# A change to a kernel

A Trainium2 kernel in Tile. Each change is traced through the code before it is run; then its result is given, and at the end why.

## The inputs

From the reference program:

~~~python
D_MODEL = 1024
BATCH = 1
SEQ = 1024
DEPTH = 1
DEC_BATCH = 8
DEC_SEQ = 1
PAST_LEN = 4096
PAGE_SIZE = 128
N_HEADS = 8
N_KV_HEADS = 2
HEAD_DIM = 64
ATTN_WIDTH = N_HEADS * HEAD_DIM
KV_WIDTH = N_KV_HEADS * HEAD_DIM
IDX_HEADS = 4
IDX_DIM = 64
TOPK_MAX = 256
Q_BLOCK = 128
GDN_HEADS = 4
GDN_DK = 128
GDN_DV = 128
GDN_KW = GDN_HEADS * GDN_DK
GDN_VW = GDN_HEADS * GDN_DV
CONV_W = 4
CONV_DIM = 2 * GDN_KW + GDN_VW
GDN_CHUNK = 64
MIX_WIDTH = ATTN_WIDTH + GDN_VW
MEM_LEN = 256
MEM_HEADS = 4
MEM_HEAD_DIM = 64
MEM_WIDTH = MEM_HEADS * MEM_HEAD_DIM
D_FF = -(-8 * D_MODEL // (3 * 256)) * 256
IN_SPLITS = (ATTN_WIDTH, KV_WIDTH, KV_WIDTH, IDX_HEADS * IDX_DIM, IDX_DIM, IDX_HEADS,
             GDN_KW, GDN_KW, GDN_VW, GDN_VW, GDN_HEADS, GDN_HEADS)
SPLIT_POINTS = tuple(int(s) for s in np.cumsum(IN_SPLITS)[:-1])
IN_WIDTH = int(sum(IN_SPLITS))
kernel_name = 'hybrid_dsa_gdn_decoder_step'
F32 = jnp.float32
~~~

The reference program's inputs, by name, type and shape:

~~~text
x_prompt: float32 [1, 1024, 1024]
x_sample: float32 [8, 1, 1024]
mem_prompt: float32 [1, 256, 1024]
cache_k: float32 [1, 320, 128, 2, 64]
cache_v: float32 [1, 320, 128, 2, 64]
cache_kidx: float32 [1, 320, 128, 64]
page_table: int32 [8, 32]
state_conv: float32 [1, 8, 3, 1536]
state_ssm: float32 [1, 8, 4, 128, 128]
cache_mem_k: float32 [1, 8, 256, 4, 64]
cache_mem_v: float32 [1, 8, 256, 4, 64]
attn_norm_g: float32 [1, 1024]
w_in: float32 [1, 1024, 3148]
q_norm_g: float32 [1, 64]
k_norm_g: float32 [1, 64]
conv_w: float32 [1, 4, 1536]
a_log: float32 [1, 4]
dt_bias: float32 [1, 4]
gdn_norm_g: float32 [1, 128]
w_out: float32 [1, 1024, 1024]
xattn_norm_g: float32 [1, 1024]
mem_norm_g: float32 [1, 1024]
w_mq: float32 [1, 1024, 256]
w_mk: float32 [1, 1024, 256]
w_mv: float32 [1, 1024, 256]
mq_norm_g: float32 [1, 64]
mk_norm_g: float32 [1, 64]
w_mo: float32 [1, 256, 1024]
ffn_norm_g: float32 [1, 1024]
w_gate: float32 [1, 1024, 2816]
w_up: float32 [1, 1024, 2816]
w_down: float32 [1, 2816, 1024]
~~~

## The kernel

This version passes the check below. Parts that the changes do not touch are left out, as marked.

~~~python
from itertools import chain, cycle
import concourse.bass as bass
import concourse.tile as tile
from concourse import mybir
F32 = mybir.dt.float32
FR = mybir.dt.float32r
BF = mybir.dt.bfloat16
I32 = mybir.dt.int32
U16 = mybir.dt.uint16
I16 = mybir.dt.int16
AF = mybir.ActivationFunctionType
OP = mybir.AluOpType
AX = mybir.AxisListType
PSUM = bass.MemoryType.PSUM
DRAM = bass.MemoryType.DRAM
D = 1024
T = 1024
NS = 8
NT = T + NS
KD = D // 128
GROUPS = ((0, 384), (384, 384), (768, 264))
GROUPS2 = ((0, 512), (512, 256), (768, 264))
HN = 512
UW = 1040
EPS = 1e-6
BIG = 1e30
C_QI, C_KI, C_GAB = 768, 1024, 3140
C_Q, C_K, C_V = 0, 512, 640
C_GQ, C_GK, C_GV, C_GZ = 1092, 1604, 2116, 2628
def f32(ap):
    return ap.bitcast(F32)
class Kernel:
    def __init__(self, tc, ins, outs):
        self.tc, self.nc, self.i, self.o = tc, tc.nc, ins, outs
        self.side, self.G = [], GROUPS
        self.set, self.set_users, self.bw = None, [], 512
    def mm(self, out, lhsT, rhs, start, stop):
        return self.nc.tensor.matmul(out, lhsT, rhs, start=start, stop=stop)
    def tr(self, out, in_, p):
        return self.nc.tensor.transpose(out, in_, self.ident[:p, :p])
    def unit(self, name, shape=None, dt=F32):
        return self.u.tile(shape or [128, UW], dt, name=name, tag="u")
    def ft(self, name, shape=None, dt=F32):
        return self.fp.tile(shape or [128, 388], dt, name=name, tag="f")
    def bt(self, name, shape=None):
        return self.hp.tile(shape or [128, self.bw], F32, name=name, tag="b", bufs=self.nB)
    def ht(self, name, shape=None, dt=F32):
        return self.hp.tile(shape or [128, 512], dt, name=name, tag="h")
    def bank(self, tag, name):
        if tag in ("ma", "mb"):
            return self.halves[:, 1 if tag == "mb" else 0]
        return self.ps.tile([128, 512], F32, name=name, tag=tag, bufs=self.nb[tag])
    def run(self, *threads):
        live = [[g, r, 0.0, u] for g, r, u in threads]
        while live:
# ... lines 56 to 66 left out
    def drain(self):
        for t in self.side:
            for _ in t[0]:
                pass
        self.side = []
    def table(self, ins, name):
        order = mybir.DependencyInfo(mybir.DependencyClass.NoSync, mybir.DependencyReason.DATA)
        dep = lambda a, b: self.tc.add_manual_dep(a.ins, b.ins.name, order, reason="activation tables")
        if name != self.set:
            pre = self.nc.scalar.preload_act_table_set(name)
            for u in self.set_users:
                dep(pre, u)
            self.set, self.set_pre, self.set_users = name, pre, []
        dep(ins, self.set_pre)
        self.set_users.append(ins)
    def exp(self, out, in_, **kw):
        self.table(self.nc.scalar.activation(out, in_, AF.Exp, **kw), "natural_log_exp_and_others")
    def ln(self, out, in_, **kw):
        self.table(self.nc.scalar.activation(out, in_, AF.Ln, **kw), "natural_log_exp_and_others")
    def silu(self, out, in_):
        self.table(self.nc.scalar.activation(out, in_, AF.Silu), "silu_and_others")
    def load_w(self, src, kt, n):
        raw = self.raw_w(kt, n)
        self.nc.sync.dma_start(raw, src.rearrange("(k p) c -> p k c", p=128))
        return self.split_w(raw)
    def raw_w(self, kt, n):
        return self.wp.tile([128, kt, n], F32, name="raw", tag="raw", bufs=2)
    def split_w(self, raw):
        shape = list(raw.shape)
        wh = self.wp.tile(shape, FR, name="wh", tag="wh", bufs=2)
        wl = self.wp.tile(shape, FR, name="wl", tag="wl", bufs=2)
        self.nc.scalar.copy(wh, raw)
        self.nc.gpsimd.tensor_sub(wl, raw, f32(wh))
        return wh, wl
    def proj(self, wh, wl, c0, m, g, ps, kt=KD, act=None, halo=0, close=True):
        g0, n = self.G[g]
        g0, n = g0 - halo, n + halo
        act = act or (lambda k: (self.AH[:, k, g0:g0 + n], self.AL[:, k, g0:g0 + n]))
        for k in range(kt):
            h, l = wh[:, k, c0:c0 + m], wl[:, k, c0:c0 + m]
            ah, al = act(k)
            self.mm(ps[:m, :n], h, ah, k == 0, False)
            self.mm(ps[:m, :n], h, al, False, False)
            self.mm(ps[:m, :n], l, ah, False, close and k == kt - 1)
    def split(self, src, h, l):
        self.nc.scalar.copy(h, src)
        self.nc.vector.tensor_sub(l, src, f32(h))
    def rstd(self, out, sums, scale):
        p = out.shape[0]
        self.ln(out, sums, bias=self.eps[:p], scale=scale)
        self.exp(out, out, scale=-0.5)
    def consts(self):
        nc, c = self.nc, self.c
        jp = c.tile([128, 128], I32, name="jp")
        nc.gpsimd.iota(jp, pattern=[[1, 128]], base=0, channel_multiplier=-1)
        self.ident = c.tile([128, 128], F32, name="ident")
        nc.vector.tensor_scalar(self.ident, jp, 0.0, None, op0=OP.is_equal)
        self.ones = c.tile([128, 128], F32, name="ones")
        nc.vector.memset(self.ones, 1.0)
        self.blk = c.tile([128, 128], F32, name="blk")
# ... lines 127 to 129 left out
        self.upper = c.tile([128, 128], F32, name="upper")
        nc.vector.tensor_scalar(self.upper, jp, 0.0, None, op0=OP.is_ge)
        self.eps = c.tile([128, 1], F32, name="eps")
        nc.vector.memset(self.eps, EPS)
        self.half = c.tile([128, 1], F32, name="half")
        nc.vector.memset(self.half, 0.5)
    def gains(self):
# ... lines 137 to 148 left out
        vc = c.tile([128, nrow], F32, name="vc")
# ... lines 150 to 154 left out
        self.alog = c.tile([128, 4], F32, name="alog")
        nc.sync.dma_start(self.alog, i["a_log"].to_broadcast([128, 4]))
        self.dtb = c.tile([128, 4], F32, name="dtb")
        nc.sync.dma_start(self.dtb, i["dt_bias"].to_broadcast([128, 4]))
    def norm_in(self, x, n, gb, dst, parts=2, banks=("sc", "sc"), eng=None):
        nc = self.nc
        xn = self.unit("xn", [128, D])
        ss = self.sm.tile([128, 2], F32, name="ss", tag="ss", bufs=3)
# ... lines 163 to 176 left out
        def load(t):
            n = 128 if t < 8 else NS
            x = self.unit("x", [128, D])
            nc.sync.dma_start(x[:n], self.i["x_prompt"][0, t * 128:(t + 1) * 128] if t < 8 else
                              self.i["x_sample"].rearrange("b o d -> (b o) d"))
            return x, n
# ... lines 183 to 193 left out
    def stage_ab(self):
        nc = self.nc
        w_in = self.i["w_in"][0]
        raw = self.raw_w(KD, 76)
        nc.sync.dma_start(raw[:, :, 0:68], w_in[:, C_KI:C_KI + 68].rearrange("(k p) c -> p k c", p=128))
        nc.sync.dma_start(raw[:, :, 68:76], w_in[:, C_GAB:C_GAB + 8].rearrange("(k p) c -> p k c", p=128))
        wh, wl = self.split_w(raw)
# ... lines 201 to 205 left out
        self.nat = self.k1.tile([128, 9, 76], F32, name="nat")
# ... lines 207 to 219 left out
        self.wi = self.k1.tile([128, 9, 4], F32, name="wi")
        nc.vector.tensor_scalar(self.wi, self.nat[:, :, 64:68], 0.5, None, op0=OP.mult)
    def stage_index_proj(self):
# ... lines 223 to 232 left out
        self.qi_s = self.k1.tile([128, 2, NS], F32, name="qi_s")
# ... lines 234 to 244 left out
    def stack(self, src, g0, n, qa, qb):
        nc = self.nc
        s = slice(g0, g0 + n)
        nc.scalar.copy(qa[0:64, s], src[0:64, :n])
        nc.vector.tensor_sub(qa[64:128, s], src[0:64, :n], f32(qa[0:64, s]))
        nc.scalar.copy(qb[64:128, s], src[64:128, :n])
        nc.vector.tensor_sub(qb[0:64, s], src[64:128, :n], f32(qb[64:128, s]))
    def stage_scores(self):
        nc = self.nc
        self.score, self.low = {}, {}
        for i in range(2, 8):
# ... lines 256 to 273 left out
            self.score[i] = self.scp.tile([128, nk], BF, name=f"score{i}")
            self.low[i] = self.lop.tile([128, nk], U16, name=f"low{i}")
            nc.scalar.copy(self.score[i], sc[:, :nk].bitcast(BF).rearrange("p (n two) -> p n two", two=2)[:, :, 1])
            nc.vector.tensor_copy(self.low[i], sc[:, :nk].bitcast(U16).rearrange("p (n two) -> p n two", two=2)[:, :, 0])
    def stage_topk(self):
        nc, K, V = self.nc, 256.0, self.nc.vector
        tl = list(range(2, 8))
        n, na = len(tl), len(tl) - 2
        t = lambda name, m=n: self.k1.tile([128, m], F32, name="tk_" + name)
        cnt, tmpc, pos, sg, ag, need, P, A, H, aim = (t(x) for x in ("cnt", "tmp", "pos", "sg", "ag", "need", "P", "A", "H", "aim"))
# ... lines 284 to 286 left out
        junk = lambda: self.tk.tile([128, 1024], BF, name="tkj", tag="junk")
        def on_dve(data, t, op, js):
            for j in js:
                i = tl[j]
                V.tensor_scalar(junk()[:, :(i + 1) * 128], data[i], t[:, j:j + 1], None, op0=op, op1=OP.add,
                                accum_out=cnt[:, j:j + 1])
                if j % 2:
                    yield
        def aims(need):
            V.tensor_copy(aim[:, :na], need[:, :na])
            for j in range(na, n):
                V.tensor_scalar(aim[:, j:j + 1], need[:, j:j + 1], 2.0, -128.0 * (tl[j] + 1), op0=OP.mult, op1=OP.add)
        def search(data, first, bits):
            V.memset(P, first + float(1 << (bits - 1)))
            for b in range(bits - 1, -1, -1):
                V.tensor_scalar(nb, P[:, na:], -1.0, 0.5, op0=OP.mult, op1=OP.add)
                for j in range(na, n):
                    nk = (tl[j] + 1) * 128
                    x = self.tk.tile([128, 1024], BF, name="tka", tag="sign")
# ... lines 306 to 312 left out
        for i in tl:
            nk = (i + 1) * 128
            w = self.tk.tile([128, 1024], BF, name="tkw", tag="w")[:, :nk]
# ... lines 316 to 324 left out
        V.tensor_scalar(pos, H, 0.0, None, op0=OP.is_ge)
# ... lines 326 to 329 left out
        for j, i in enumerate(tl):
            nk = (i + 1) * 128
            eq = self.tk.tile([128, 1024], BF, name="tkeq", tag="eq")
            V.tensor_scalar(eq[:, :nk], hi[i], H[:, j:j + 1], None, op0=OP.is_equal)
            w = self.tk.tile([128, 1024], U16, name="tkw", tag="w")
# ... lines 335 to 341 left out
        for j, i in enumerate(tl):
            nk = (i + 1) * 128
            w = self.tk.tile([128, 1024], U16, name="tkw", tag="w")[:, :nk]
            m = self.tk.tile([128, 1024], BF, name="tkm", tag="m")[:, :nk]
            eq = self.tk.tile([128, 1024], BF, name="tkeq", tag="eq")[:, :nk]
# ... lines 347 to 360 left out
    def head_norm(self, p, n, gain, out, sq, tag='mm'):
        nc = self.nc
        sq = sq[:, :n]
        nc.scalar.activation(sq, p[:, :n], AF.Square)
        p2 = self.bank(tag, "pss")
        self.mm(p2[:, :n], self.blk, sq, True, True)
        self.rstd(sq, p2[:, :n], 1.0 / 64)
        nc.vector.scalar_tensor_tensor(out, p[:, :n], gain, sq, op0=OP.mult, op1=OP.mult)
# ... lines 369 to 383 left out
    def stage_kvq(self):
        nc, V = self.nc, self.nc.vector
        w_in = self.i["w_in"][0]
        wh, wl = self.load_w(w_in[:, C_K:C_K + 128], KD, 128)
        nats = self.keep.tile([NS, 128], F32, name="knats")
# ... lines 389 to 394 left out
        wh, wl = self.load_w(w_in[:, C_V:C_V + 128], KD, 128)
        self.vnats = self.keep.tile([NS, 128], F32, name="vnats")
# ... lines 397 to 416 left out
    def stack_k(self, g):
        nc = self.nc
        h, l = (self.pp.tile([128, T], FR, name=f"k{x}{g}") for x in "hl")
# ... lines 420 to 429 left out
    def stack_q(self, i):
        nc = self.nc
        q = self.up.tile([128, 4, 128], F32, name="qld", tag="qld", bufs=1)
        nc.sync.dma_start(q, self.qscr[i // 3][:, :, 128 * (i % 3):128 * (i % 3) + 128].rearrange("t p q -> p t q"))
        qs = self.up.tile([128, 4, 2, 128], FR, name="qst", tag="qst", bufs=2)
        nc.scalar.copy(qs[0:64, :, 0], q[0:64])
        nc.vector.tensor_sub(qs[64:128, :, 0], q[0:64], f32(qs[0:64, :, 0]))
        nc.scalar.copy(qs[64:128, :, 1], q[64:128])
        nc.vector.tensor_sub(qs[0:64, :, 1], q[64:128], f32(qs[64:128, :, 1]))
        return qs
    def causal_bias(self):
        self.cbias = self.keep.tile([128, 256], F32, name="cbias")
        self.nc.vector.memset(self.cbias[:, 0:128], 0.0)
        self.nc.gpsimd.affine_select(self.cbias[:, 128:256], self.cbias[:, 0:128], pattern=[[-1, 128]], compare_op=OP.is_ge,
                                     fill=-BIG, base=0, channel_multiplier=1)
    def attend_logits(self, i, t, qs, P):
        nc, V = self.nc, self.nc.vector
        nk, g = (i + 1) * 128, t // 2
        bias = self.score[i] if i >= 2 else self.cbias[:, 128 * (1 - i):256]
        for r in range(2):
            L = self.lg.tile([128, 1024], F32, name="L", tag="L", bufs=self.nL)
            st = self.sm.tile([128, 6], F32, name="ast", tag="ast", bufs=8)
# ... lines 452 to 464 left out
    def attend_values(self, i, t, P):
        nc, V = self.nc, self.nc.vector
        g = t // 2
        q = slice(i * 128, i * 128 + 128)
        tile = lambda name, dt: self.late.tile([128, 512], dt, name=name, tag="h", bufs=self.nH)
        p = self.bank("po", "po")
        po, rs = p[:, 0:128], p[:, 128:256]
        def products(kts, h):
            for kt in kts:
                for r in range(2):
                    c = 256 * (kt - kts[0]) + 128 * r
                    self.mm(po[64 * r:64 * r + 64], self.v32[:, kt, 64 * g:64 * g + 64], h[:, c:c + 128], kt == 0, kt == i)
# ... lines 477 to 494 left out
        ob = self.late.tile([128, 128], F32, name="ob", tag="ob", bufs=2)
# ... lines 496 to 499 left out
    def stage_attend(self, qs):
        values = None
        for i in range(7, -1, -1):
            if i < 7:
                qs = self.stack_q(i)
            for t in range(4):
                if i == 7 and t == 1:
                    self.stack_k(1)
                P = []
# ... lines 509 to 517 left out
    def stage_front(self, *heads):
        for h in heads:
            yield from self.gdn_front(h)
    def scan_pair(self, th, *heads):
        yield from self.gdn_scan(th, *heads)
    def stage_tables(self):
        nc, c = self.nc, self.keep
        def t(name, shape=(128, 9, 4), pool=None):
            return (pool or c).tile(list(shape), F32, name=name)
        def bc(ap):
            return ap[:, None, :].to_broadcast([128, 9, 4])
        a, b = self.nat[:, :, 68:72], self.nat[:, :, 72:76]
        x, e, u, r, g = (t("t" + y, pool=self.k1) for y in "xeurg")
        V = nc.vector
# ... lines 532 to 534 left out
        V.tensor_scalar(u, e, 1.0, None, op0=OP.add)
# ... lines 536 to 538 left out
        V.tensor_scalar(g, u, 0.0, None, op0=OP.is_equal)
# ... lines 540 to 544 left out
        V.scalar_tensor_tensor(r, x, 0.0, r, op0=OP.max, op1=OP.add)
# ... lines 546 to 550 left out
        V.tensor_scalar(u, u, 1.0, None, op0=OP.add)
# ... lines 552 to 571 left out
        self.stT = self.k1.tile([128, 12, 24], F32, name="stT")
# ... lines 573 to 581 left out
        self.ctail = self.k1.tile([128, 3, 12], F32, name="ctail")
        self.cnew = self.k1.tile([128, NS, 12], F32, name="cnew")
        x, y = self.ht("pxj", [128, 128], I32), self.ht("pidx", [128, 128], I32)
        nc.gpsimd.iota(x, pattern=[[1, 128]], base=0, channel_multiplier=0)
        nc.gpsimd.iota(y, pattern=[[0, 128]], base=0, channel_multiplier=1)
        V.tensor_tensor(x, x, y, op=OP.bitwise_xor)
# ... lines 588 to 590 left out
        for b in (32, 64):
            m = self.keep.tile([128, 128], F32, name=f"mlev{b}")
# ... lines 593 to 597 left out
        self.bd32 = self.keep.tile([128, 128], F32, name="bd32")
        V.tensor_scalar(self.bd32, x, 32.0, -1.0, op0=OP.is_lt, op1=OP.mult)
        self.invY = self.keep.tile([64, 32, 32], F32, name="invY")
        self.invT = self.keep.tile([64, 256], F32, name="invT")
        dr = lambda name, shape: self.dr.tile(shape, F32, name=name)
# ... lines 603 to 607 left out
        self.gsam = c.tile([128, 4, 4, NS], F32, name="gsam")
        self.rq, self.rq2, self.c3 = (t(x, (128, 4, 8)) for x in ("rq", "rq2", "c3"))
        self.qsam = c.tile([128, 4, NS], F32, name="qsam")
        self.kn = c.tile([128, NT], F32, name="kn")
        self.v32 = c.tile([128, 8, 128], F32, name="v32")
    def gdn_front(self, h):
        nc, V = self.nc, self.nc.vector
# ... lines 615 to 652 left out
    def gdn_prep(self, h, part, nc4, tags):
        nc, V = self.nc, self.nc.vector
        N = 128 * nc4
        gt = lambda name, c3=True: self.gp.tile([128, nc4, 128] if c3 else [128, N], F32, name=name,
                                                tag="g" if nc4 == 4 else "qb")
        sm = lambda name: self.sm.tile([128, nc4], F32, name=name, tag=name, bufs=2)
# ... lines 659 to 664 left out
        def chunks(src):
            p = self.bank(next(tags), "pch")
            for c in range(nc4):
                self.tr(p[:, 128 * c:128 * c + 128], src[:, 128 * c:128 * c + 128], 128)
            return q3(p[:, :N])
# ... lines 670 to 747 left out
    def prep(self, nc4, tags, *heads):
        tags = cycle(tags)
        for h in heads:
            for part in range(8 // nc4):
                yield from self.gdn_prep(h, part, nc4, tags)
        if heads[0] == 0:
            yield from self.gdn_invert(0)
    def gdn_merge(self, h, quarter, th, out):
        nc, V, G = self.nc, self.nc.vector, self.nc.gpsimd
        gq = lambda name: self.gp.tile([128, 2, 128], F32, name=name, tag="m" + th, bufs=self.nM)
        sm = lambda name, shape, bufs=1: self.sm.tile(shape, F32, name=name, tag=name + th, bufs=bufs)
        bank = lambda name: self.bank("m" + th, name)
        u, qq = 2 * h + quarter // 2, quarter % 2
        A, X = gq("A"), gq("X")
        U = self.gp.tile([128, 2, 128], F32, name="Uq", tag="q" + th)
# ... lines 763 to 800 left out
    def gdn_chain(self, h, quarter, th, U, s, o):
        nc, V = self.nc, self.nc.vector
        gq = lambda name, c3=True: self.gp.tile([128, 2, 128] if c3 else [128, 256], F32, name=name, tag="q" + th)
        sm = lambda name, shape, bufs=1: self.sm.tile(shape, F32, name=name, tag=name + th, bufs=bufs)
# ... lines 805 to 814 left out
        for c in range(2):
            n = n0 + c
            r = slice(128 * c, 128 * c + 128)
            R = vb[:, c]
            p = self.bank("g" + th, "pch")
            if n:
                self.mm(p[:, 0:128], kT[:, r], s[0], True, True)
                R = sm("R", [128, 128])
# ... lines 823 to 839 left out
    def gdn_output(self, h, quarter, th, o):
        nc, V = self.nc, self.nc.vector
        gt = lambda name: self.late.tile([128, 256], F32, name=name, tag="t", bufs=4)
        sm = lambda name, shape, bufs=1: self.sm.tile(shape, F32, name=name, tag=name + th, bufs=bufs)
# ... lines 844 to 852 left out
        yield
        V.tensor_tensor(o, o, so[:, :, None].to_broadcast([128, 2, 128]), op=OP.mult)
        p = self.bank("at", "pot")
        for c in range(2):
# ... lines 857 to 861 left out
    def gdn_scan(self, th, *heads):
        units = [(h, quarter) for h in heads for quarter in range(4)]
        U, last = [], iter(())
        yield from self.gdn_merge(*units[0], th, U)
        for k, (h, quarter) in enumerate(units):
            if quarter == 0:
# ... lines 868 to 877 left out
            U = nxt
            if quarter == 3:
                self.nc.sync.dma_start(self.o["ssm_prompt"][0, 0, h], s[0])
        yield from last
    def gdn_sample(self, h):
        nc, V = self.nc, self.nc.vector
        gq = lambda name, shape: self.gp.tile(shape, F32, name=name, tag="s", bufs=self.nS)
        sm = lambda name, shape: self.sm.tile(shape, F32, name=name, tag=name, bufs=1)
# ... lines 886 to 896 left out
        vn, junk, on = vv[:, 1], jo[:, 0], jo[:, 1]
# ... lines 898 to 923 left out
        nc.scalar.activation(junk, on, AF.Square, accum_out=sc[:, 5:6])
# ... lines 925 to 936 left out
        for b2 in range(4):
            bb = slice(2 * b2, 2 * b2 + 2)
            vd = gq("vd", [NS, 2, 128])
            V.tensor_tensor(vd, vn[:, None, :].to_broadcast([NS, 2, 128]),
                            self.ident[:NS, bb, None].to_broadcast([NS, 2, 128]), op=OP.mult)
            x = st[b2]
            nc.gpsimd.tensor_tensor(x, x, self.egb[:, h, bb, None].to_broadcast([128, 2, 128]), op=OP.mult)
            p = self.bank(("at", "al")[b2 % 2], "psu")
            self.mm(p[:, :256], nat[:, 0], vd.rearrange("p b d -> p (b d)"), True, True)
# ... lines 946 to 948 left out
    def stage_conv_out(self):
        nc = self.nc
        p = self.bank("tp", "pct")
        o = self.ht("cto", [128, 2, 128])
        self.tr(p[:36, 0:128], self.ctail.rearrange("p a b -> p (a b)"), 128)
        self.tr(p[:96, 128:256], self.cnew.rearrange("p a b -> p (a b)"), 128)
        nc.scalar.copy(o[:36, 0], p[:36, 0:128])
        nc.scalar.copy(o[:96, 1], p[:96, 128:256])
        cs = self.o["conv_sample"][0]
        nc.scalar.dma_start(self.o["conv_prompt"][0, 0].rearrange("j (t c) -> (j t) c", c=128), o[:36, 0])
        for b in range(NS):
            nc.scalar.dma_start(cs[b, 2].rearrange("(t c) -> t c", c=128), o[12 * b:12 * b + 12, 1])
    def stage_sample_scores(self):
        nc, V = self.nc, self.nc.vector
        kp = self.k1
        pt = kp.tile([128, 2], I32, name="pt")
        nc.sync.dma_start(pt, self.i["page_table"].rearrange("(a b) p -> (b p) a", a=2))
        idx = kp.tile([128, 16, 2], I32, name="ptx")
# ... lines 967 to 972 left out
        for h in range(4):
            for par in range(2):
                src = qi[64 * (h % 2):64 * (h % 2) + 64, h // 2]
                for odd in range(2):
                    c = 40 * odd + 4 * par + h
                    V.tensor_copy(q2[64 * par:64 * par + 64, c:c + 64 * 3 + 1:64], src[:, odd:NS:2])
        wsel = self.tk.tile([128, 16], F32, name="wsel")
        wcol = self.tk.tile([128, 1], F32, name="wcol")
# ... lines 981 to 983 left out
        for a in range(4):
            V.tensor_tensor(wr[:, 32 * a:32 * a + 16].rearrange("p (k h) -> p k h", h=4),
                            self.wi[:NS, 8, None, :].to_broadcast([NS, 4, 4]), m[:, a], op=OP.mult)
        p = self.bank("sk", "pwc")
        self.mm(p[:, 0:1], wr, self.ones[:NS, 0:1], True, True)
        V.tensor_copy(wcol, p[:, 0:1])
        V.tensor_scalar(wsel, self.msk_g4, wcol, None, op0=OP.mult)
        src = self.i["cache_kidx"][0].rearrange("n (c j) d -> (n c) (j d)", c=16)
        self.S = kp.tile([128, 260], F32, name="S")
        ssc = self.dr.tile([16, 2048], F32, name="ssc16")
        def gather(c):
            r = [self.ht("gat") for _ in range(2)]
            for half in range(2):
                nc.gpsimd.indirect_dma_start(out=r[half], out_offset=None, in_=src,
                                             in_offset=bass.IndirectOffsetOnAxis(ap=idx[:, c, half:half + 1], axis=0))
            return r
        def finish(c, p, rel):
            self.mm(p[:16, 128:256], wsel, rel, True, True)
            o = self.tk.tile([16, 128], F32, name="s16", tag="s16")
            nc.scalar.copy(o, p[:16, 128:256])
            nc.scalar.dma_start(ssc[:, 128 * c:128 * c + 128], o)
        g, last = gather(0), None
        for c in range(16):
# ... lines 1007 to 1010 left out
            for half in range(2):
                p = self.bank("sk", "pkt")
                for j in range(4):
                    self.tr(p[:, 128 * j:128 * j + 128], g[half][:, 128 * j:128 * j + 128], 128)
# ... lines 1015 to 1019 left out
            pa = self.bank("tp", "pss")
            for odd in range(2):
                for a in range(4):
                    bb = 2 * a + odd
                    self.mm(pa[32 * a:32 * a + 32, 0:128], qz[:, bb], kts[bb // 4][:, :, 32 * (bb % 4):32 * (bb % 4) + 32],
                            odd == 0, odd == 1)
            rel = self.tk.tile([128, 128], F32, name="rel_s", tag="rel_s")
            nc.scalar.activation(rel, pa[:, 0:128], AF.Relu, scale=0.125)
            last = c, pa, rel
            yield
        finish(*last)
        p = self.bank("sk", "pqn")
        for t in range(2):
            self.tr(p[:NS, 128 * t:128 * t + 128], qi[:, t], 128)
        pr = self.ht("pr", [NS, 4, 64])
        V.tensor_tensor(pr, p[:NS, 0:256].rearrange("p (h d) -> p h d", d=64), self.nat[:NS, 8, None, 0:64].to_broadcast([NS, 4, 64]),
                        op=OP.mult)
        sn = self.ht("sn", [NS, 8])
        V.tensor_reduce(sn[:, 0:4], pr, axis=AX.X, op=OP.add)
        V.tensor_scalar(sn[:, 0:4], sn[:, 0:4], 0.125, 0.0, op0=OP.mult, op1=OP.max)
        V.tensor_mul(sn[:, 0:4], sn[:, 0:4], self.wi[:NS, 8])
        V.tensor_reduce(sn[:, 4:5], sn[:, 0:4], axis=AX.X, op=OP.add)
        V.tensor_scalar(sn[:, 4:5], sn[:, 4:5], 0.0, None, op0=OP.add)
        p = self.bank("sk", "psl")
        self.mm(p[:, 0:1], self.first16, sn[:, 4:5], True, True)
        V.tensor_tensor(self.S[:, 256:257], p[:, 0:1], self.notfirst, op=OP.add)
# ... lines 1046 to 1048 left out
    def sample_consts(self):
        nc, V = self.nc, self.nc.vector
        I = self.k1.tile
        def iota(name, shape, pattern, base, cm):
            t = self.ht(name, shape, I32)
            nc.gpsimd.iota(t, pattern=pattern, base=base, channel_multiplier=cm)
            return t
        t = iota("i_b", [NS, 64], [[1, 64]], 0, -8)
        a = self.ht("m_b0", [NS, 64])
        self.msk_b = I([NS, 64], F32, name="msk_b")
        V.tensor_scalar(a, t, 0.0, None, op0=OP.is_ge)
        V.scalar_tensor_tensor(self.msk_b, t, 8.0, a, op0=OP.is_lt, op1=OP.mult)
        t = iota("i_g4", [128, 16], [[-32, 4], [-4, 4]], 0, 1)
        a = self.ht("m_g0", [128, 16])
        self.msk_g4 = I([128, 16], F32, name="msk_g4")
        V.tensor_scalar(a, t, 0.0, None, op0=OP.is_ge)
        V.scalar_tensor_tensor(self.msk_g4, t, 4.0, a, op0=OP.is_lt, op1=OP.mult)
        x = iota("i_x", [128, 128], [[1, 128]], 0, 0)
        y = iota("i_y", [128, 128], [[0, 128]], 0, 1)
        V.tensor_tensor(x, x, y, op=OP.bitwise_xor)
        self.blk16 = I([128, 128], F32, name="blk16")
        V.tensor_scalar(self.blk16, x, 16.0, None, op0=OP.is_lt)
        t = iota("i_f", [NS, 128], [[1, 128]], 0, -16)
        self.first16 = I([NS, 128], F32, name="first16")
        V.tensor_scalar(self.first16, t, 0.0, None, op0=OP.is_equal)
        t = iota("i_p", [128, 1], [[0, 1]], 0, 1)
        V.tensor_scalar(t, t, 15, None, op0=OP.bitwise_and)
        self.notfirst = I([128, 1], F32, name="notfirst")
        V.tensor_scalar(self.notfirst, t, 0.0, -3e38, op0=OP.is_gt, op1=OP.mult)
        self.pre16 = self.keep.tile([128, 128], BF, name="pre16")
        V.tensor_sub(self.pre16, self.upper, self.ident)
        V.tensor_mul(self.pre16, self.pre16, self.blk16)
        t = iota("i_s", [128, 64], [[-16, 8], [0, 8]], 0, 1)
        a = self.ht("m_s0", [128, 64])
        self.seqsel = self.keep.tile([128, 64], F32, name="seqsel")
        V.tensor_scalar(a, t, 0.0, None, op0=OP.is_ge)
        V.scalar_tensor_tensor(self.seqsel, t, 16.0, a, op0=OP.is_lt, op1=OP.mult)
        t = iota("i_t", [64, 8], [[-8, 8]], 0, 1)
        a = self.ht("m_t0", [64, 8])
        self.bsel = self.keep.tile([64, 8], F32, name="bsel")
        V.tensor_scalar(a, t, 0.0, None, op0=OP.is_ge)
        V.scalar_tensor_tensor(self.bsel, t, 8.0, a, op0=OP.is_lt, op1=OP.mult)
        y = iota("i_pos", [128, 8, 32], [[-2, 8], [-128, 32]], 8191, 0)
        pr = iota("i_pr", [128, 1], [[0, 1]], 0, 1)
        u = self.ht("i_u", [128, 1], I32)
        off = self.ht("posoff", [128, 2])
        V.tensor_scalar(u, pr, 7, None, op0=OP.bitwise_and)
        V.tensor_scalar(off[:, 0:1], u, -16.0, None, op0=OP.mult)
        V.tensor_scalar(u, pr, 3, 1, op0=OP.logical_shift_right, op1=OP.bitwise_and)
        V.tensor_sub(off[:, 0:1], off[:, 0:1], u)
        self.rpos = I([128, 260], F32, name="rpos")
        V.memset(self.rpos, 8191.0 - 4096.0)
        V.tensor_scalar(self.rpos[:, 0:256], y.rearrange("p a b -> p (a b)"), off[:, 0:1], None, op0=OP.add)
        self.iota16 = self.keep.tile([128, 16], F32, name="iota16")
        nc.gpsimd.iota(self.iota16, pattern=[[1, 16]], base=0, channel_multiplier=0, allow_small_or_imprecise_dtypes=True)
        jj = iota("i_j", [128, 2, 8, 2, 8], [[8, 2], [0, 8], [1, 2], [16, 8]], 0, 0)
        V.tensor_scalar(u, pr, 5, 1, op0=OP.logical_shift_right, op1=OP.logical_shift_left)
        V.tensor_copy(off[:, 1:2], u)
        self.jT = self.keep.tile([128, 256], F32, name="jT")
        V.tensor_scalar(self.jT, jj.rearrange("p a b c d -> p (a b c d)"), off[:, 1:2], None, op0=OP.add)
    def stage_sample_topk(self):
        nc, V, K, N = self.nc, self.nc.vector, 256.0, 257
        kp, S = self.k1, self.S
        t1 = lambda n, dt=F32: kp.tile([128, 1], dt, name="sk_" + n)
        B, tmp, pos, sg, ag, need, P, dig = (t1(n) for n in ("B", "tmp", "pos", "sg", "ag", "need", "P", "dig"))
        t7 = lambda n, dt=F32: kp.tile([128, 7], dt, name="sk_" + n)
        cnt, T7, junk7, step = (t7(n) for n in ("cnt", "T", "junk7", "step"))
        cb, thr = t1("cb", BF), t7("thr", I32)
        ss = kp.tile([128, 15], F32, name="sk_ss")
        hi = kp.tile([128, 260], BF, name="sk_hi")
        lo = kp.tile([128, 260], U16, name="sk_lo")
        eq = kp.tile([128, 260], BF, name="sk_eq")
        y = kp.tile([128, 260], U16, name="sk_y")
        junk = self.tk.tile([128, 4, 260], BF, name="sk_junk")
        w = kp.tile([128, 260], F32, name="sk_w")
        self.sel = sel = self.keep.tile([128, 260], F32, name="sk_sel")
        V.tensor_copy(hi[:, :N], S.bitcast(BF).rearrange("p (n two) -> p n two", two=2)[:, :N, 1])
        def count(data, op, *ts):
            n = len(ts)
            for j, t in enumerate(ts):
                V.tensor_scalar(junk[:, j % 4, :N], data[:, :N], t, None, op0=op, op1=OP.add, accum_out=cnt[:, j:j + 1])
            p = self.bank("sk", "pcn")
            self.mm(p[:, 0:n], self.blk16, cnt[:, 0:n], True, True)
            return p[:, 0:n]
        for j in range(7):
            V.memset(step[:, j:j + 1], float(j + 1))
        c = count(hi, OP.is_ge, 0.0)
        V.tensor_scalar(pos, c, K, None, op0=OP.is_ge)
        V.tensor_scalar(B, pos, 65536.0, -65536.0, op0=OP.mult, op1=OP.add)
        V.tensor_scalar(sg, pos, 2.0, -1.0, op0=OP.mult, op1=OP.add)
# ... lines 1139 to 1142 left out
        H = f32(thr)
        for b, n in [(b, 7) for b in range(12, -1, -3)]:
            V.tensor_scalar(thr[:, :n], step[:, :n], ss[:, b:b + 1], B, op0=OP.mult, op1=OP.add)
            c = count(hi, OP.is_ge, *(H[:, j:j + 1] for j in range(n)))
            V.tensor_scalar(junk7[:, :n], c, K, None, op0=OP.is_ge, op1=OP.add, accum_out=dig)
            V.scalar_tensor_tensor(B, dig, ss[:, b:b + 1], B, op0=OP.mult, op1=OP.add)
            yield
        V.tensor_copy(thr[:, 0:1], B)
        H = H[:, 0:1]
        c = count(hi, OP.is_gt, H)
        V.tensor_scalar(need, c, -1.0, K, op0=OP.mult, op1=OP.add)
        V.tensor_scalar(eq[:, :N], hi[:, :N], H, None, op0=OP.is_equal)
        V.tensor_scalar(w[:, :N], S.bitcast(U16).rearrange("p (n two) -> p n two", two=2)[:, :N, 0], sg, ag, op0=OP.mult, op1=OP.add)
        V.tensor_mul(lo[:, :N], w[:, :N], eq[:, :N])
        def radix(data, bits):
            V.memset(P, 0.0)
            for b, n in [(bits - 1, 1)] + [(b, 7) for b in range(bits - 4, -1, -3)]:
                V.tensor_scalar(T7[:, :n], step[:, :n], float(1 << b), P, op0=OP.mult, op1=OP.add)
                c = count(data, OP.is_ge, *(T7[:, j:j + 1] for j in range(n)))
                V.tensor_scalar(junk7[:, :n], c, need, None, op0=OP.is_ge, op1=OP.add, accum_out=dig)
                V.scalar_tensor_tensor(P, dig, float(1 << b), P, op0=OP.mult, op1=OP.add)
                yield
        yield from radix(lo, 16)
        c = count(lo, OP.is_gt, P)
        V.tensor_sub(need, need, c)
        V.scalar_tensor_tensor(eq[:, :N], lo[:, :N], P, eq[:, :N], op0=OP.is_equal, op1=OP.mult)
        V.tensor_scalar(sel[:, :N], lo[:, :N], P, None, op0=OP.is_gt)
        V.scalar_tensor_tensor(sel[:, :N], hi[:, :N], H, sel[:, :N], op0=OP.is_gt, op1=OP.add)
        V.tensor_mul(y[:, :N], eq[:, :N], self.rpos[:, :N])
        yield from radix(y, 13)
        V.scalar_tensor_tensor(sel[:, :N], y[:, :N], P, sel[:, :N], op0=OP.is_ge, op1=OP.add)
        yield
    def stage_sample_rows(self):
        nc, V, sel = self.nc, self.nc.vector, self.sel
        sm = lambda name, shape, dt=F32: self.sm.tile(shape, dt, name=name, tag=name, bufs=1)
        gq = lambda name, shape, dt=F32: self.gp.tile(shape, dt, name=name, tag="r", bufs=5)
        ph = sm("sr_ph", [128, NS], I32)
        for q in range(4):
            nc.sync.dma_start(ph[32 * q:32 * q + 32], self.i["page_table"].rearrange("b p -> p b"), allow_slow_non_contiguous=True)
        cb, tmp, self.selself = sm("sr_cb", [128, 1], BF), sm("sr_tmp", [128, 1]), sm("selself", [64, 1])
        p1, p2 = sm("sr_p1", [128, NS]), sm("sr_p2", [128, NS], I32)
        w = gq("sr_w", [128, 256])
        V.tensor_tensor_scan(w, self.ones[:, 0:1].to_broadcast([128, 256]), sel[:, :256], 0.0, op0=OP.mult, op1=OP.add)
        V.tensor_copy(cb, w[:, 255:256])
        p = self.bank("al", "pof")
        self.mm(p[:, 0:1], self.pre16, cb, True, True)
        V.tensor_copy(tmp, p[:, 0:1])
        V.scalar_tensor_tensor(w, w, tmp, sel[:, :256], op0=OP.add, op1=OP.mult)
        self.mm(p[:64, 4:5], self.seqsel, sel[:, 256:257], True, True)
        V.tensor_copy(self.selself, p[:64, 4:5])
        yield
        p = self.bank("at", "pwt")
        for half in range(2):
            self.tr(p[:, 128 * half:128 * half + 128], w[:, 128 * half:128 * half + 128], 128)
        sl, ia, ic = (gq("sr_" + x, [128, 256], I32) for x in ("sl", "ia", "ic"))
        V.tensor_scalar(sl, p[:, 0:256], -1.0, None, op0=OP.add)
        V.tensor_scalar(ia, sl, 4, None, op0=OP.arith_shift_right)
        V.tensor_scalar(ic, sl, 15, None, op0=OP.bitwise_and)
        V.tensor_scalar(p2, ph, 1, None, op0=OP.arith_shift_right)
        V.tensor_copy(p1, p2)
        V.tensor_scalar(p2, ph, 1, 7, op0=OP.bitwise_and, op1=OP.logical_shift_left)
        lov = gq("sr_lov", [128, 2, NS, 16])
        for half in range(2):
            V.tensor_tensor(lov[:, half], self.jT.rearrange("p (a b c) -> p a b c", a=2, c=16)[:, half],
                            p2[:, :, None].to_broadcast([128, NS, 16]), op=OP.add)
        yield
        cols = lambda t, half, b: t.rearrange("p (a b c) -> p a b c", a=2, c=16)[:, half, b, :, None].to_broadcast([128, 16, 16])
        iob = self.iota16[:, None, :].to_broadcast([128, 16, 16])
        f = sm("sr_f", [16, NS, 2, 16])
        for b in range(NS):
            p = self.bank("al", "pcm")
            for half in range(2):
                hot, rv = gq("sr_hot", [128, 2, 16, 16], BF), gq("sr_rv", [128, 16, 2, 16], BF)
                V.tensor_tensor(hot[:, 0], cols(ia, half, b), iob, op=OP.is_equal)
                V.tensor_tensor(hot[:, 1], cols(ic, half, b), iob, op=OP.is_equal)
                nc.scalar.activation(rv[:, :, 0], hot[:, 1], AF.Copy, scale=p1[:, b:b + 1])
                V.tensor_tensor(rv[:, :, 1], hot[:, 1], lov[:, half, b, :, None].to_broadcast([128, 16, 16]), op=OP.mult)
                for k in range(16):
                    self.mm(p[:16, 0:32], hot[:, 0, k], rv[:, k].rearrange("p a b -> p (a b)"), half == 0 and k == 0,
                            half == 1 and k == 15)
            nc.scalar.copy(f[:, b], p[:16, 0:32].rearrange("p (a c) -> p a c", c=16))
            yield
        fi = gq("sr_fi", [16, NS, 16], I32)
        V.scalar_tensor_tensor(fi, f[:, :, 0], 256.0, f[:, :, 1], op0=OP.mult, op1=OP.add)
        scr = self.dr.tile([NS, 256], I32, name="slots")
        nc.sync.dma_start(scr.rearrange("b (a c) -> a b c", c=16), fi)
        self.rows = sm("rows_s", [128, NS, 2], I32)
        nc.sync.dma_start(self.rows, scr.rearrange("b (h p) -> p b h", p=128), allow_slow_non_contiguous=True)
        yield
    def stage_sample_attend(self):
        nc, V = self.nc, self.nc.vector
        sa = lambda name, shape, bufs=1, dt=F32: self.late.tile(shape, dt, name=name, tag=name, bufs=bufs)
# ... lines 1235 to 1242 left out
        L = sa("Ls", [64, 260], 1)
        def gather(src, b):
            g = [sa("kg", [128, 128], 4) for _ in range(2)]
            for half in range(2):
                off = bass.IndirectOffsetOnAxis(ap=self.rows[:, b, half:half + 1], axis=0)
                nc.gpsimd.indirect_dma_start(out=g[half], out_offset=None, in_=src, in_offset=off)
            return g
        nxt = gather(kc, 0)
# ... lines 1251 to 1277 left out
        ps = sa("psf", [64, 8], 1)
# ... lines 1279 to 1329 left out
    def residual(self, o, g, p):
        nc = self.nc
        g0, n = self.G[g]
        x, sq = self.xT[:, o, g0:g0 + n], self.sq[:, g0:g0 + n]
        nc.vector.tensor_add(x, x, p[:, :n])
        if o == 0:
            nc.scalar.activation(sq, x, AF.Square)
        else:
            t = self.bt("sqt")
            nc.scalar.activation(t[:, :n], x, AF.Square)
            nc.gpsimd.tensor_add(sq, sq, t[:, :n])
    def scaled(self, g, gain, rs):
        nc = self.nc
        g0, n = self.G[g]
        s = slice(g0, g0 + n)
        for k in range(KD):
            nc.scalar.activation(self.AH[:, k, s], self.xT[:, k, s], AF.Copy, scale=gain[:, k:k + 1])
            nc.vector.scalar_tensor_tensor(self.AL[:, k, s], self.xT[:, k, s], gain[:, k:k + 1], f32(self.AH[:, k, s]),
                                           op0=OP.mult, op1=OP.subtract)
        self.rms(g, rs)
    def rms(self, g, rs):
        g0, n = self.G[g]
        s = slice(g0, g0 + n)
        p = self.bank("sc", "pnt")
        self.mm(p[:, :n], self.ones, self.sq[:, s], True, True)
        self.rstd(rs[:, s], p[:, :n], 1.0 / D)
    def normed(self, out, k, s):
        self.nc.vector.scalar_tensor_tensor(out, self.xT[:, k, s], self.g_f[:, k:k + 1], self.rs[:, s], op0=OP.mult, op1=OP.mult)
    def stage_mem_kv(self):
        nc, V = self.nc, self.nc.vector
        gb = self.unit("gb", [128, D])
        nc.sync.dma_start(gb, self.i["mem_norm_g"].to_broadcast([128, D]))
        mh, ml = ([self.mkp.tile([128, 2, 256], FR, name="m" + x, tag="h", bufs=8) for _ in range(4)] for x in "hl")
        for t in range(2):
# ... lines 1364 to 1368 left out
        for which in range(2):
            dst = self.o["memv_prompt" if which else "memk_prompt"][0, 0].rearrange("(m p) h d -> p m (h d)", p=128)
            for t in range(2):
# ... lines 1372 to 1379 left out
                if which == 0:
                    self.head_norm(p, 256, self.g_mk, mt, self.bt("sq"), "sc")
                    for s in range(2):
                        src = mt[64 * s:64 * s + 64]
                        a, b = slice(64 * s, 64 * s + 64), slice(64 - 64 * s, 128 - 64 * s)
                        H, L = self.mkh[:, 2 * t + s], self.mkl[:, 2 * t + s]
# ... lines 1386 to 1398 left out
    def mem_q(self, *groups):
        nc, V = self.nc, self.nc.vector
        base = self.G[groups[0]][0]
        self.mq[base // 512] = mq = [self.mkp.tile([128, 512], FR, name="mq", tag="mq", bufs=4) for _ in range(4)]
        for g in groups:
            self.scaled(g, self.g_x, self.rs)
        for _ in range(0):
# ... lines 1406 to 1419 left out
    def mem_attend(self, t, *pairs):
        nc, V = self.nc, self.nc.vector
        big = lambda name, dt=F32: self.mkp.tile([128, 512], dt, name=name, tag="h", bufs=8)
        lt, pt_ = (('sc', 'sk'), ('sc', 'sk'))[t]
        def logits(pair, hd):
            pl = self.bank(lt, "pml")
# ... lines 1426 to 1431 left out
            st = self.sm.tile([128, 4, 2], F32, name="mst", tag="mst", bufs=6)
            P = big("mP")
# ... lines 1434 to 1439 left out
        def transposed(P):
            pt = self.bank(pt_, "pmt")
            for m in range(2):
                for j in range(2):
                    self.tr(pt[:, 256 * m + 128 * j:256 * m + 128 * j + 128], P[:, 256 * j + 128 * m:256 * j + 128 * m + 128], 128)
            h = big("mph")
            nc.scalar.copy(h, pt)
            return h
        for pair in pairs:
# ... lines 1449 to 1455 left out
            p = self.bank("mm", "pmo")
            po, pr = p[:, 0:256], p[:, 256:512]
            for m in range(2):
                for s in range(2):
# ... lines 1460 to 1470 left out
    def both(self, *pairs):
        a, b = self.mem_attend(0, *pairs), self.mem_attend(1, *pairs)
        for _ in zip(a, b):
            yield
        for _ in chain(a, b):
            yield
# ... lines 1477 to 1494 left out
    def mem_sample(self):
        nc, V = self.nc, self.nc.vector
        big = lambda name, shape: self.mkp.tile(shape, F32, name=name, tag="hs", bufs=2)
        qz = self.mkp.tile([128, 2, NS, 4], F32, name="mqz")
# ... lines 1499 to 1504 left out
        def load(src, b):
            x = self.mkp.tile([128, 2, 256], F32, name="mkv", tag="ks", bufs=2)
            nc.gpsimd.dma_start(x, self.i[src][0, b].rearrange("(m p) h d -> p m (h d)", p=128))
            return x
# ... lines 1509 to 1520 left out
        L = self.bt("mLs", [128, 2, 256])
        st = self.sm.tile([128, 4, 2], F32, name="mss", tag="mss", bufs=1)
# ... lines 1523 to 1549 left out
    def stage_mem(self):
# ... lines 1551 to 1554 left out
        E = self.E
# ... lines 1556 to 1558 left out
        self.tp = self.tc.alloc_tile_pool(name="T", bufs=1, side="right")
        self.T = {t: tuple(self.tp.tile([128, 4, HN + NS], FR, name=f"T{t}{x}") for x in "hl") for t in (2, 3, 4)}
        self.run([self.combine(), 1.0, 0], [chain(*(self.early(u) for u in range(E + 6, 11))), 3.0, 0])
        self.nc.sync.dma_start(self.scrT, self.xT)
    def combine(self):
        G, V = self.nc.gpsimd, self.nc.vector
# ... lines 1565 to 1585 left out
    def corner(self, wh, wl, p, j):
        for k in range(4 * j, 4 * j + 4):
            self.three(p, wh[:, k], wl[:, k], self.AH[:, k, :HN], self.AL[:, k, :HN], k % 4 == 0, k % 4 == 3)
    def three(self, p, h, l, ah, al, first, last):
        self.mm(p, h, ah, first, False)
        self.mm(p, h, al, False, False)
        self.mm(p, l, ah, False, last)
    def keep_p1(self, s1, p):
        self.nc.gpsimd.memset(s1[:, HN:], 0.0)
        self.nc.scalar.copy(s1[:, :HN], p)
# ... lines 1596 to 1610 left out
    def first(self, u, kind, s1, p, sg):
        V = self.nc.vector
        if kind == "gate":
            V.tensor_add(sg[:, 0], s1, p)
            self.silu(sg[:, 0], sg[:, 0])
        else:
            V.tensor_add(sg[:, 1], s1, p)
            self.nc.gpsimd.tensor_mul(sg[:, 1], sg[:, 0], sg[:, 1])
            self.nc.sync.dma_start(self.scrF[2 * u, :, 0:HN], sg[:, 1])
    def unit_product(self, u):
        nc, V = self.nc, self.nc.vector
# ... lines 1622 to 1628 left out
        for kind in ("gate", "up"):
# ... lines 1630 to 1639 left out
            def total(x, y, op=V.tensor_sub):
                t = self.gw.tile([128, 4, 128], F32, name="S", tag="S", bufs=3)
                op(t, x, y)
                return t
            def halve(j, x):
                h, l = (self.gw.tile([128, 4, 128], FR, name="s" + y, tag="s" + y, bufs=7) for y in "hl")
                nc.scalar.copy(h, x)
                nc.gpsimd.tensor_sub(l, x, f32(h))
                parts[j] = h, l
# ... lines 1649 to 1656 left out
            def product(j, op, name):
                h, l = parts[j]
                banks = []
                for c in halves:
                    p = self.bank("g", name)
                    for k in range(4):
                        self.three(p[:, :w // 2], h[:, k], l[:, k], *ops[op](k, c), k == 0, k == 3)
                    banks.append(p)
                return banks
            def plus(out, x, banks):
                for p, c in zip(banks, halves):
                    V.tensor_add(out[:, c], x[:, c], p[:, :w // 2])
# ... lines 1669 to 1677 left out
            uu = self.gv.tile([128, 2, w], F32, name="uu", tag="uu", bufs=3)
# ... lines 1679 to 1703 left out
        nc, V = self.nc, self.nc.vector
# ... lines 1705 to 1731 left out
    def fetch(self, f, h, l, s):
        a = self.unit("af")[:, :s.stop - s.start]
        self.nc.sync.dma_start(a, self.scrF[f, :, s])
        self.split(a, h[:, s], l[:, s])
    def stage_down(self, after_units):
# ... lines 1737 to 1749 left out
        more = [[self.du.tile([128, UW], FR, name="d" + x, tag="d")[:, :NT] for x in "hl"] for _ in range(7)]
# ... lines 1751 to 1756 left out
    def build(self):
        tc, nc = self.tc, self.nc
        P = tc.alloc_tile_pool
        self.nb = {"mm": 3, "tp": 1, "sc": 2, "sk": 2}
        self.ps = P(name="ps", bufs=1, space=PSUM)
# ... lines 1762 to 1764 left out
        self.AH = self.act.tile([128, KD, NT], FR, name="AH")
        self.AL = self.act.tile([128, KD, NT], FR, name="AL")
# ... lines 1767 to 1769 left out
        self.fp = P(name="fp", bufs=8)
# ... lines 1771 to 1773 left out
        self.k1 = P(name="k1", bufs=1, side="right")
# ... lines 1775 to 1799 left out
        self.ps = P(name="psA", bufs=1, space=PSUM)
        self.halves = self.ps.tile([128, 2, 256], F32, name="halves")
# ... lines 1802 to 1818 left out
        self.ps = P(name="psB", bufs=1, space=PSUM)
        self.wp = P(name="wB", bufs=1, side="right")
        self.u = P(name="uB", bufs=5)
        self.scrT, self.scrF = self.dr.tile([128, KD, NT], F32, name="scrT"), self.dr.tile([22, 128, NT], F32, name="scrF")
        self.E, self.scrS = 0, self.dr.tile([11, 128, 2, HN + NS], F32, name="scrS")
        self.keep = P(name="keepB", bufs=1)
        k = lambda name, shape, dt=F32: self.keep.tile(shape, dt, name=name)
# ... lines 1826 to 1830 left out
        m = lambda name, shape, dt=FR: self.mkp.tile(shape, dt, name=name)
# ... lines 1832 to 1838 left out
        self.ps = P(name="psG", bufs=1, space=PSUM)
# ... lines 1840 to 1843 left out
        def after_units():
            for p in (self.tp, self.gw, self.gv):
                p.release()
            self.keep = P(name="keepD", bufs=1)
            self.xT = self.keep.tile([128, KD, NT], F32, name="xT")
            self.du = P(name="du", bufs=14)
# ... lines 1850 to 1852 left out
    def sample_gen(self):
        yield from self.stage_sample_scores()
        yield from self.stage_sample_topk()
_INS = ['x_prompt', 'x_sample', 'mem_prompt', 'cache_k', 'cache_v', 'cache_kidx', 'page_table', 'state_conv', 'state_ssm',
# ... lines 1857 to 1859 left out
_OUTS = [('y_prompt', (1, 1024, 1024)), ('y_sample', (8, 1, 1024)), ('k_prompt', (1, 1, 1024, 2, 64)),
# ... lines 1861 to 1864 left out
def kernel(**inputs):
# ... lines 1866 to 1870 left out
    for name in _INS:
        a = _np.ascontiguousarray(inputs[name])
        arrays[f"in_{name}"] = a
        ins[name] = nc.dram_tensor(f"in_{name}", a.shape, mybir.dt.from_np(a.dtype), kind="ExternalInput").ap()
    for name, shape in _OUTS:
        outs[name] = nc.dram_tensor(f"out_{name}", shape, F32, kind="ExternalOutput").ap()
# ... lines 1877 to 1881 left out
~~~

## The check

Each version is built for the chip and then run in the instruction-level simulator with its race detector on. The run must end, and the outputs must be finite and agree with the reference within bounds. A version can fail by a data race, a semaphore race, a deadlock, NaN or inf, wrong values, a read of memory that it has not written, or a refusal by the build. The simulator fills memory that was never written with NaN and refuses most reads of bytes that still belong to an earlier tile. Tile gives a tile its slot at its first write; tiles of one tag take their slots in the order in which the code first writes them, while other ready work may be reordered; a deadlock over slots is found when the kernel is built.

## Change 1, to the kernel above

~~~diff
--- before.py
+++ after.py
@@ -1088,17 +1088,16 @@
         self.bsel = self.keep.tile([64, 8], F32, name="bsel")
         V.tensor_scalar(a, t, 0.0, None, op0=OP.is_ge)
         V.scalar_tensor_tensor(self.bsel, t, 8.0, a, op0=OP.is_lt, op1=OP.mult)
-        y = iota("i_pos", [128, 8, 32], [[-2, 8], [-128, 32]], 8191, 0)
+        y = iota("i_c", [128, 128], [[0, 16], [1, 8]], 0, 0)
         pr = iota("i_pr", [128, 1], [[0, 1]], 0, 1)
         u = self.ht("i_u", [128, 1], I32)
         off = self.ht("posoff", [128, 2])
         V.tensor_scalar(u, pr, 7, None, op0=OP.bitwise_and)
-        V.tensor_scalar(off[:, 0:1], u, -16.0, None, op0=OP.mult)
-        V.tensor_scalar(u, pr, 3, 1, op0=OP.logical_shift_right, op1=OP.bitwise_and)
-        V.tensor_sub(off[:, 0:1], off[:, 0:1], u)
-        self.rpos = I([128, 260], F32, name="rpos")
-        V.memset(self.rpos, 8191.0 - 4096.0)
-        V.tensor_scalar(self.rpos[:, 0:256], y.rearrange("p a b -> p (a b)"), off[:, 0:1], None, op0=OP.add)
+        V.tensor_copy(off[:, 0:1], u)
+        self.rank = [I([128, 128], BF, name=f"rank{m}") for m in range(4)]
+        for m, op in zip(self.rank, (OP.is_lt, OP.is_gt, OP.is_equal)):
+            V.scalar_tensor_tensor(m, y, off[:, 0:1], self.blk16, op0=op, op1=OP.mult)
+        V.scalar_tensor_tensor(self.rank[3], self.upper, -1.0, self.rank[2], op0=OP.add, op1=OP.mult)
         self.iota16 = self.keep.tile([128, 16], F32, name="iota16")
         nc.gpsimd.iota(self.iota16, pattern=[[1, 16]], base=0, channel_multiplier=0, allow_small_or_imprecise_dtypes=True)
         jj = iota("i_j", [128, 2, 8, 2, 8], [[8, 2], [0, 8], [1, 2], [16, 8]], 0, 0)
@@ -1118,7 +1117,6 @@
         hi = kp.tile([128, 260], BF, name="sk_hi")
         lo = kp.tile([128, 260], U16, name="sk_lo")
         eq = kp.tile([128, 260], BF, name="sk_eq")
-        y = kp.tile([128, 260], U16, name="sk_y")
         junk = self.tk.tile([128, 4, 260], BF, name="sk_junk")
         w = kp.tile([128, 260], F32, name="sk_w")
         self.sel = sel = self.keep.tile([128, 260], F32, name="sk_sel")
@@ -1168,9 +1166,21 @@
         V.scalar_tensor_tensor(eq[:, :N], lo[:, :N], P, eq[:, :N], op0=OP.is_equal, op1=OP.mult)
         V.tensor_scalar(sel[:, :N], lo[:, :N], P, None, op0=OP.is_gt)
         V.scalar_tensor_tensor(sel[:, :N], hi[:, :N], H, sel[:, :N], op0=OP.is_gt, op1=OP.add)
-        V.tensor_mul(y[:, :N], eq[:, :N], self.rpos[:, :N])
-        yield from radix(y, 13)
-        V.scalar_tensor_tensor(sel[:, :N], y[:, :N], P, sel[:, :N], op0=OP.is_ge, op1=OP.add)
+        run = kp.tile([128, 257], BF, name="sk_run")
+        V.memset(run[:, 0:1], 0.0)
+        ep = kp.tile([128, 256], BF, name="sk_ep")
+        V.tensor_copy(ep.rearrange("p (g j) -> p j g", j=8), eq[:, :256].rearrange("p (j g) -> p j g", g=32))
+        V.tensor_tensor_scan(run[:, 1:], self.ones[:, 0:1].to_broadcast([128, 256]), ep, 0.0, op0=OP.mult, op1=OP.add)
+        p = self.bank("sk", "prk")
+        less, more, same, odd = self.rank
+        for m, x in ((less, run[:, None, 0:256:8].to_broadcast([128, 8, 32])), (more, run[:, None, 8:257:8].to_broadcast([128, 8, 32])),
+                     (same, run[:, 1:].rearrange("p (g j) -> p j g", j=8)), (odd, eq[:, :256].rearrange("p (j g) -> p j g", g=32))):
+            self.mm(p[:, 0:256].rearrange("p (j g) -> p j g", g=32), m, x, m is less, m is odd)
+        for m in (less, more, same):
+            self.mm(p[:, 256:257], m, run[:, 256:257], m is less, m is same)
+        V.scalar_tensor_tensor(w[:, :256], p[:, :256], need, eq[:, :256], op0=OP.is_le, op1=OP.mult)
+        V.scalar_tensor_tensor(w[:, 256:257], p[:, 256:257], need, eq[:, 256:257], op0=OP.is_lt, op1=OP.mult)
+        V.tensor_add(sel[:, :N], sel[:, :N], w[:, :N])
         yield
     def stage_sample_rows(self):
         nc, V, sel = self.nc, self.nc.vector, self.sel
~~~

### Trace

1. The hunks in order.
 - `sample_consts`: the position iota `i_pos` becomes `i_c`, [128,128] I32 on tag "h". `off[:, 0:1]` becomes plain `p & 7`. `self.rpos` ([128,260] F32 in k1) goes, and four [128,128] BF tiles `rank0..rank3` arrive in k1.
 - `stage_sample_topk`, top: `sk_y` (U16, 260) goes.
 - `stage_sample_topk`, tail: the product with `rpos`, `radix(y, 13)` and its `is_ge` give way to `sk_run` (BF, 257), `sk_ep` (BF, 256), one scan, 4 + 3 matmuls into an "sk" bank, two compares into `w`, and one add into `sel`.

2. What must be reproduced? The old `i_pos` at column 32j+g holds 8191 - 2j - 128g. The old offset is -16*(p&7) - (p>>3 & 1). So an entry's position is 128g + 16c + 2j + o (above 4096 after the constant is folded in), with c = p&7 and o = bit 3 of p. The order is g first, then c, then j, then o. Column 256 holds 4095, below every cached entry's value, so it comes last. The old code took the `need` largest values, which are the earliest positions among ties.

3. The new masks. `i_c` with pattern `[[0, 16], [1, 8]]` fills 16*8 = 128 elements with col&7. A flat tile under a two-level pattern is the same form as `i_s`, 8*8 into [128,64]. Since `mm` contracts over the source partition p and yields output row col, `less[p,col]` is (col&7 < p&7) inside the 16-row block: the source has larger c. `more` is the reverse and `same` is equal c. `rank[3]` is (upper - 1)*same, and `upper` is 1 for col >= p, so it is -1 only for source p > col with equal c. In a block of 16 that is p = col + 8, source o = 1 and output o = 0. All values are 0, 1 or -1, exact in bf16.

4. Prefix tile. `ep` is written at 8g+j from `eq` at 32j+g. The scan writes `run[:, 1:]`, 256 values, and the memset writes `run[:, 0:1]`, so all 257 are written before a matmul reads them. run[8g] counts groups below g, run[8g+8] counts through g, and run[1+8g+j] counts through (g,j). Slice `0:256:8` gives 0..248, 32 values; `8:257:8` gives 8..256, 32 values. First: g=0 reads run[0]=0 and run[8]. Middle: g=15 reads run[120] and run[128]. Last: g=31 reads run[248] and run[256].

5. Does the sum give the inclusive rank? Larger c adds only groups below g; smaller c adds group g whole; equal c adds through j for both partitions. For an output with o = 0, the partner's entry at the same (j,g) comes later, and `odd` subtracts exactly that `eq`. For o = 1 the o = 0 partner comes earlier and stays counted. The result includes the entry itself, so `is_le need` selects ranks 1..need. The orders match step 2.

6. Column 256. `less`, `more` and `same` together cover all 16 rows, so p[:,256] is the total of tied cached entries. Its own rank would be total + 1, hence `is_lt need`. On rows other than the first, S there holds -3e38 from `notfirst`; the bf16 threshold lies at one of the real scores, so `eq` is 0 there. This agrees with the old ordering.

7. Does the narrow dtype lose counts? A per-partition count reaches at most 256, and bf16 holds every integer up to 256. The PSUM sum is at most 16*256 = 4096 in fp32. `need` is F32. Nothing rounds, even if the scan's running value were rounded to the output dtype at each step.

8. Do the two groups in one bank clash? The first group starts at `less` and stops at `odd`. Then column 256 starts again with `m is less`. The Trainium skill's page on PSUM says a first matmul clears bits over the bank, not data, and that harm comes only to a group still open. The first is finished, so columns 0..255 keep their sums. The second group's later matmuls touch column 256, whose bit its own first one set. Size: 257*4 = 1028 bytes within 2048.

9. Operands. All lhsT and rhs are BF, so no matmul mixes widths. Output and rhs are both [128,8,32], or [128,1]. The VectorE compares take one PSUM tensor, `p`, plus `eq` in SBUF with a pointer scalar, within the one-PSUM-input rule. `run[:, 1:]` starts 2 bytes in; the skill's SBUF page lets bf16 start at any multiple of 2 bytes. The scan mixes an F32 broadcast of `ones` with a BF input; the printed scan in `stage_sample_rows` uses two F32 inputs and an F32 output. Whether the builder objects to a BF scan output as low-precision accumulation is not shown by any printed line. It stays a residual risk.

10. Who writes each read, and are old readers left? `blk16` is written above the masks, and `upper` in `consts`. `rank[2]` is written by the zip loop's third trip, before `rank[3]` reads it. `off[:, 0:1]` is copied from `u` before use, and `u` is rewritten only later, which Tile orders. The printed readers of `rpos` and `sk_y` are all removed. `w` is written on 0..255 and on 256, then read on 0..256; its earlier use for `lo` precedes in order.

11. Slots. In `sample_consts` the "h" sequence is still y, pr, u, off, then jj, with y last read before jj is first written, so slot demand is unchanged. In the topk tail, `p` takes an "sk" slot once; the last `c` is read by `V.tensor_sub(need, need, c)` before it. The tiles in k1 carry distinct names. The matmuls wait on the scan, the memset of `run[:, 0:1]`, `eq` and the masks, and none of these waits on `p`, so no cycle forms through `p`. Dropping `radix(y, 13)` removes one trip at b=12 and four at b=9,6,3,0, thus five yields. `run` is partly left out, but the printed bank use crosses no yield there.

12. Space in k1. Removed: 1040 and 520 bytes, rounded to 32 as 1056 + 544 = 1600. Added: 4*256 + 544 + 512 = 2080. Growth is 480 bytes per partition. The pool total cannot be formed because `build` is partly left out.

13. Weighing. The riskiest numerical access is the restart in column 256 of a bank holding finished sums, closed by `m is odd` stopping the first group beforehand. The rank algebra matches the removed position order, including the `odd` correction and the last column. What remains is a possible build objection to the bf16 scan and 480 bytes of growth. The forecast is that the version passes.

Verdict before the run: it passes the check (chance of passing: 84 in 100).

### Result

The version passed the check. It also gave the right result on a Trainium2 chip.

## Why change 1 passed

A near version deadlocked:

~~~text
DeadlockException: Deadlock detected!
Tile rank_601 (needed by I-605, InstTensorScalarPtr from kernel.py::1099) is waiting for a slot of tag 'rank' (without tag= or offset=, a tile's tag is its name) of pool 'k1' (bufs=1); all of that tag's slots are held by rank_600.
Tile z_3607 (needed by I-3608, InstTensorScalarPtr from kernel.py::635) is waiting for a slot of tag 'f' of pool 'fp' (bufs=8); all of that tag's slots are held by raw_3604, y_3224, y_3299, y_3347, y_3405, y_3491, y_3533, y_3603.
Tile pm_3816 (needed by I-3817, InstMatmult from kernel.py::38) is waiting for a slot of tag 'mm' of pool 'ps' (bufs=3); all of that tag's slots are held by pm_3661, pm_3694, pm_3752.
[cut]
~~~

From that version to this one:

~~~diff
--- before.py
+++ after.py
@@ -1095,5 +1095,5 @@
         V.tensor_scalar(u, pr, 7, None, op0=OP.bitwise_and)
         V.tensor_copy(off[:, 0:1], u)
-        self.rank = [I([128, 128], BF, name="rank") for _ in range(4)]
+        self.rank = [I([128, 128], BF, name=f"rank{m}") for m in range(4)]
         for m, op in zip(self.rank, (OP.is_lt, OP.is_gt, OP.is_equal)):
             V.scalar_tensor_tensor(m, y, off[:, 0:1], self.blk16, op0=op, op1=OP.mult)
~~~

The place that could most easily have broken is the naming of the four masks. `I` is `self.k1.tile`, the pool has bufs=1, and a tile without a tag takes its name as its tag. `name=f"rank{m}"` gives four tags with one slot each.

All four masks must be live together. They are written in `sample_consts` and read much later by the matmuls in `stage_sample_topk`. `less` is read in the first loop and again for column 256, after `more`, `same` and `odd` have been read.

The near version used `name="rank"` for all four. Its message says rank_601, needed by I-605, waits for a slot of tag 'rank' of pool 'k1' (bufs=1), held by rank_600. By the code, rank_600 is released only after its last matmul, while the matmuls with `more` between its two uses need rank_601. Each waits on the other. The message's waits in 'fp' and 'ps' are likely work stalled behind this one.

The deciding rule, that a tile's tag is its name, is stated in the message. The build found the deadlock, so the near version gave no program.

The arithmetic also holds: `odd` subtracts the partner's later tie, counts per partition stop at 256, exact in bf16, and the first PSUM group ends at `m is odd` before column 256 starts.

The trace in hindsight. The forecast was right. Step 11 decided the slots with "The tiles in k1 carry distinct names", though it did not say that each name is a tag with one slot or that the masks must coexist. Steps 3 to 8 carry the values.

One small falsehood: step 2 says "above 4096 after the constant is folded in". At g=31, c=7, j=7, o=1 the position is 4095, so the old value is 8191 - 4095 = 4096 exactly, still greater than column 256's 4095.

The pass settles step 9's doubt about a BF scan output and step 12's 480 bytes of growth, whose total rested on left-out lines of `build`. Step 13 ranked the column 256 restart as the riskiest numerical access and passed over the shared-name hazard.

To carry over. When a change creates several tiles in a comprehension from a pool with bufs=1 and keeps them all for later readers, check that each has its own tag (without `tag=` or `offset=`, its name), or that the tiles' own `bufs=` gives their tag a slot for each.
